# A change to a kernel

A Trainium2 kernel in raw Bass. Each change is traced through the code before it is run; then its result is given, and at the end why.

## The inputs

From the reference program:

~~~python
D_MODEL = 1024
BATCH = 1
SEQ = 1024
DEPTH = 2
DEC_BATCH = 8
DEC_SEQ = 4
PAST_LEN = 2048
PAGE_SIZE = 128
HEAD_DIM = 64
A_HEADS = 4
A_KV_HEADS = 2
IDX_HEADS = 4
IDX_DIM = 64
TOPK_MAX = 256
Q_BLOCK = 128
B_HEADS = 4
B_DK = 64
B_DV = 64
C_HEADS = 4
C_PATTERNS = ((128, 1), (512, 4), (2048, 16))
C_MAX_WINDOW = 2048
D_HEADS = 4
RET_DECAY_BASE = 5.0
ROPE_BASE = 10000.0
LIN_CHUNK = 64
N_BUCKETS = 32
MAX_DISTANCE = 2048
D_FF = -(-8 * D_MODEL // (3 * 256)) * 256
EPS = 1e-6
NEG_BIG = -1e30
F_FLOOR = 1e-30
D_IN = sum(w for _, w in IN_SPLITS)
MIX_WIDTH = (A_HEADS + C_HEADS + D_HEADS) * HEAD_DIM + B_HEADS * B_DV
kernel_name = 'hymba_style_dsa_hgrn2_dilated_retention_step'
F32 = jnp.float32
_drawn_inputs = setup_inputs
def setup_inputs(seed: int = 0) -> dict:
    key = jax.random.key(seed)
    ks = jax.random.split(key, 20)
    n_pages = PAST_LEN // PAGE_SIZE
    n_used = DEC_BATCH * n_pages
    n_pool = n_used + (n_used + 3) // 4
    c_buf = min(C_MAX_WINDOW, PAST_LEN)
    nrm = lambda k, shape, s: s * jax.random.normal(k, shape, F32)
    page_table = jax.random.permutation(ks[7], n_pool)[:n_used].reshape(DEC_BATCH, n_pages).astype(jnp.int32)
    return {
        'x_prompt': nrm(ks[0], (BATCH, SEQ, D_MODEL), 1.0),
        'x_sample': nrm(ks[1], (DEC_BATCH, DEC_SEQ, D_MODEL), 1.0),
        'cache_a_kv': nrm(ks[2], (DEPTH, n_pool, PAGE_SIZE, 2, A_KV_HEADS, HEAD_DIM), 1.0),
        'cache_a_kidx': nrm(ks[3], (DEPTH, n_pool, PAGE_SIZE, IDX_DIM), 1.0),
        'cache_c_kv': nrm(ks[4], (DEPTH, DEC_BATCH, c_buf, 2, C_HEADS, HEAD_DIM), 1.0),
        'state_hgrn': nrm(ks[5], (DEPTH, DEC_BATCH, B_HEADS, B_DK, B_DV), 1.0),
        'state_ret': nrm(ks[6], (DEPTH, DEC_BATCH, D_HEADS, HEAD_DIM, HEAD_DIM), 1.0),
        'page_table': page_table,
        'norm_mix': 1.0 + nrm(ks[8], (DEPTH, D_MODEL), 0.05),
        'w_in': nrm(ks[9], (DEPTH, D_MODEL, D_IN), D_MODEL ** -0.5),
        'hgrn_lb_logits': nrm(ks[10], (DEPTH, B_HEADS * B_DK), 1.0),
        'hgrn_norm': 1.0 + nrm(ks[11], (DEPTH, B_DV), 0.05),
        'rel_bias': nrm(ks[12], (N_BUCKETS, A_HEADS + C_HEADS), 0.1),
        'w_out': nrm(ks[13], (DEPTH, MIX_WIDTH, D_MODEL), MIX_WIDTH ** -0.5),
        'norm_ffn': 1.0 + nrm(ks[14], (DEPTH, D_MODEL), 0.05),
        'w_gate': nrm(ks[15], (DEPTH, D_MODEL, D_FF), D_MODEL ** -0.5),
        'w_up': nrm(ks[16], (DEPTH, D_MODEL, D_FF), D_MODEL ** -0.5),
        'w_down': nrm(ks[17], (DEPTH, D_FF, D_MODEL), D_FF ** -0.5),
        'norm_final': 1.0 + nrm(ks[18], (D_MODEL,), 0.05),
    }
def setup_inputs(seed=0):
    import zlib
    import numpy as np
    out = dict(_drawn_inputs(seed))
    spreads = {}
    factors = {'rel_bias': 4.374}
    for name, (base, spread) in spreads.items():
        noise = np.random.default_rng([zlib.crc32(name.encode()), seed]).standard_normal(out[name].shape)
        drawn = base * np.exp(spread * noise) if base else spread * noise
        out[name] = jnp.asarray(drawn.astype(out[name].dtype))
    for name, factor in factors.items():
        out[name] = (out[name] * factor).astype(out[name].dtype)
    return out
~~~

## The kernel

This version passes the check below. Parts that the changes do not touch are left out, as marked.

~~~python
from contextlib import ExitStack
import math
import numpy as np
import concourse.bass as bass
from concourse import mybir
F32 = mybir.dt.float32
F32R = mybir.dt.float32r
BF16 = mybir.dt.bfloat16
U32 = mybir.dt.uint32
I32 = mybir.dt.int32
ALU = mybir.AluOpType
ACT = mybir.ActivationFunctionType
AX = mybir.AxisListType.X
P = 128
D = 1024
DEPTH = 2
SEQ = 1024
NB, NT = 8, 4
NS = NB * NT
TT = SEQ + NS
KR = D // P
NCH, CW = 3, TT // 3
TILES = SEQ // P
PAST, PAGE, NPAGE, POOL = 2048, 128, 16, 160
E = 64
H = 4
# ... lines 27 to 30 left out
NEG = -1e30
# ... lines 32 to 37 left out
J_A, J_B, J_CV, J_C, J_D, J_OUT, J_GU = 0, 7, 15, 17, 21, 29, 37
# ... lines 39 to 48 left out
C_LM = _take(8 * P)
C_ID = C_LM
# ... lines 51 to 62 left out
XO, MIX, AQ, AV, BI, CR, CV, SC, SS, QZA, WORK = (
    0, 8448, 16896, 20064, 21252, 23556, 27780, 30084, 35332, 34308, 37412)
SQ, VAR = 8448, 16896
BR, WKEY, IQ, RELU, IQZ, IOWN, FLAGS = 0, 6336, 8448, 11616, 13664, 14176, 11616
IKB = [CR, CR + 2048, CR + 4096, BR]
NIK = len(IKB)
# ... lines 69 to 77 stand in the diff
KT = SC
ST, SIN, VB, KTS, ATS = KT + 2048, KT + 3072, KT + 4096, KT + 6144, KT + 6400
DILB, CP, CPT, QZC = 7168, 0, 1024, 2304
CB = [AQ, AQ + 2 * CK, BI]
ROPE, DEC, DR, DV = CR, CR + 2 * TT, AQ, CV
# ... lines 83 to 89 left out
SCO = [0, 384, 896, 1536, 2304, 3200]
def build(nc, xT, wjobs, gains, consts, bits_u, ropet, decays, onehot, linemask, relb, lblog, ptab,
# ... lines 92 to 94 left out
    with ctx:
        def sb(name, shape, dt=F32, stack=ctx):
            return stack.enter_context(nc.sbuf_tensor(name, shape, dt))
# ... lines 98 to 100 left out
            U = sb("U", [P, WORK], F32, once)
# ... lines 102 to 109 left out
        X = U[:, XO:XO + KR * TT].rearrange("p (r t) -> p r t", t=TT)
        CT = sb("CT", [P, NCONST])
        BITU = sb("BITU", [P, 32], U32)
        GN = sb("GN", [P, 2 * KR * DEPTH + KR + DEPTH])
        LBL = sb("LBL", [P, 2, DEPTH])
        LBS = sb("LBS", [P, DEPTH, 2])
# ... lines 116 to 121 stand in the diff
        bline = nc.dram_tensor("bline", (8, LINE), F32, kind="Internal").ap()
        btile = nc.dram_tensor("btile", (8, P, SEQ), F32, kind="Internal").ap()
        bsamp = nc.dram_tensor("bsamp", (8, NT, SW), F32, kind="Internal").ap()
        xres = nc.dram_tensor("xres", (P, KR, TT), F32, kind="Internal").ap()
        bdil = nc.dram_tensor("bdil", (H, NT, CW_KEYS), F32, kind="Internal").ap()
# ... lines 127 to 137 left out
        def sem(name):
# ... lines 139 to 141 left out
        nrm_sq, nrm_sum, nrm_inv, nrm_done = map(sem, ("nrm_sq", "nrm_sum", "nrm_inv", "nrm_done"))
        pj_ps, pj_ev = sem("pj_ps"), sem("pj_ev")
        out_dma, x_out, x_in = sem("out_dma"), sem("x_out"), sem("x_in")
        sc_ps, sc_relu, sc_acc = sem("sc_ps"), sem("sc_relu"), sem("sc_acc")
        iqz0, iqz = sem("iqz0"), sem("iqz")
# ... lines 147 to 154 stand in the diff
        as_k, as_qk, as_max, as_exp, as_dg, as_tr, as_pt, as_v, as_mix = map(
            sem, ("as_k", "as_qk", "as_max", "as_exp", "as_dg", "as_tr", "as_pt", "as_v", "as_mix"))
# ... lines 157 to 164 stand in the diff
            sem, ("g_sin", "g_skv", "g_sst", "g_o", "g_sq", "g_mean", "g_cen", "g_inv", "g_gate", "g_mix"))
        gu_ps, gu_silu, gu_h = sem("gu_ps"), sem("gu_silu"), sem("gu_h")
        w_split, dn_ps, dn_add = sem("w_split"), sem("dn_ps"), sem("dn_add")
        sbias_in = sem("sbias_in")
        def cst(c, n):
            return CT[:, c:c + n]
        ident = cst(C_ID, P)
        def rows(base, n):
            return U[:, base:base + n * TT].rearrange("p (r t) -> p r t", t=TT)
        aq, iq, br, cr, dr = rows(AQ, 3), rows(IQ, 3), rows(BR, 6), rows(CR, 4), rows(DR, 6)
# ... lines 175 to 179 left out
        mixa, mixb, mixc, mixd = (mixall[:, 2 * m:2 * m + 2, :] for m in range(4))
        kld, qed = Hn[:, 4:6, :], Hn[:, 6:8, :]
        scs = [U[:, SC + SCO[i - 2]:SC + SCO[i - 2] + (i + 1) * P] for i in range(2, TILES)]
        ss = U[0:NS, SS:SS + SW]
        def bc(ap, axis, n):
            dims = [list(q) for q in ap.ap]
            dims.insert(axis, [0, n])
# ... lines 187 to 193 stand in the diff
        GMIX, GFFN, HG = sm[:, 66:74], sm[:, 74:82], sm[:, 82:83]
        LB, OML, EPSC = sm[:, 83:85], sm[:, 85:87], sm[:, 90:91]
        SMX, SRS, SRC = sm[:, 87:88], sm[:, 88:89], sm[:, 89:90]
        WSEL = sm[:, 96:128]
# ... lines 198 to 229 left out
        def job_floats(j):
# ... lines 231 to 234 left out
            _, i, n = ffn_place(j)
            return 1024 if i < 2 * n else n * P
        def slot_used(j):
# ... lines 238 to 240 left out
                return wo_ps, 3 * (j - J_OUT + 1)
            p, i, n = ffn_place(j)
# ... lines 243 to 252 stand in the diff
        NB_DVE = 12
        def att_units(k):
            at = (ATT_B, ATT_D)[k]
            return U[:, at:at + 4096].rearrange("p (r a c t) -> p r a c t", r=2, a=2, c=TILES)
        ats = U[0:NS, ATS:ATS + P].rearrange("p (h t) -> p h t", h=H)
# ... lines 258 to 271 left out
        def pages(eng, L, pool_ap, dst, done, n, part=0):
            _, places = nc.values_load_multi_w_load_instructions(
# ... lines 274 to 281 left out
        def _(pool):
            with pool.Fori(0, DEPTH) as L:
                def load(j, n):
                    if j >= NSLOT:
                        pool.wait_ge(*slot_used(j - NSLOT))
# ... lines 287 to 295 stand in the diff
                pool.sem_inc(scrap, 1)
                pool.drain().then_inc(layer_done, 1)
# ... lines 298 to 300 left out
        def _(sp):
# ... lines 302 to 317 left out
            for h in range(H):
                src = bsamp[4 + h]
                sp.dma_start(bdil[h, :, 0:384].rearrange("t (j r) -> t j r", r=4),
                             src[:, 0:1536].rearrange("t (j r) -> t j r", r=16)[:, :, 0:4]).then_inc(line_tab, 16)
                sp.dma_start(bdil[h, :, 384:CW_KEYS], src[:, 1536:SW]).then_inc(line_tab, 16)
            sp.wait_ge(line_tab, 16 * 18)
            with sp.Fori(0, DEPTH) as L:
                outs = [0]
                def lay(a):
                    s = a[bass.ds(L, 1)]
                    return s.rearrange({3: "a p n -> (a p) n", 4: "a p r n -> (a p) r n"}[len(s.shape)])
# ... lines 329 to 339 stand in the diff
                    if n == 3:
                        sp.wait_ge(nrm_done, 3)
                        sp.wait_ge(x_out, 16)
                    pages(sp, L, ikT, IKB[n % NIK], ik_in[n], n, n // NIK * 64)
                sp.wait_ge(pj_ev, 4 * len(PI))
# ... lines 345 to 347 left out
                for n in (0, 2, 1):
                    if n == 1:
                        sp.wait_ge(ss_ps, 1)
                    pages(sp, L, kT_pool, KB[n], kp_in[n], n)
                sp.wait_ge(pj_ev, 4 * (PA[-1] + 1))
                store(lay(akT), aq[:, 2, :])
                sp.wait_ge(pj_ev, 4 * (PC[-1] + 1))
                store(lay(ckTo), cr[:, 2:4, :])
                store(lay(cvP), ncv[:, 0:8, :])
                store(lay(cvS), ncv[0:NS, 8, :])
# ... lines 358 to 360 left out
                for n in (0, 1, 2, 4, 6):
# ... lines 362 to 364 left out
                        sp.wait_ge(as_k, 8)
                    elif n > 2:
# ... lines 367 to 383 stand in the diff
                    sp.dma_start(U[:, CB[n % 3]:CB[n % 3] + 2 * CK],
                                 ckT[bass.ds(L * NB + n, 1)].rearrange("a p n -> (a p) n")).then_inc(kp_in[n % 3], 16)
# ... lines 386 to 392 left out
                sp.wait_ge(out_dma, 144)
                sp.wait_ge(as_mix, 2)
                sp.dma_start(X, xres).then_inc(x_in, 16)
                sp.dma_start(U[:, ROPE:ROPE + 2 * TT], ropet).then_inc(tab_in, 16)
# ... lines 397 to 410 left out
        def _(pe):
# ... lines 412 to 459 left out
            def score_sample():
# ... lines 461 to 473 left out
                for b in range(5):
                    w = 512 if b < 4 else NS
                    m = mm(PS[0:NS, b, 0:w], WSEL, U[:, BR + b * 512:BR + b * 512 + w],
# ... lines 477 to 518 stand in the diff
                for n in range(NB):
                    pe.wait_ge(kp_in[n % 3], 16 * NPAGE * (n // 3 + 1))
                    q = U[:, QZA + n * P:QZA + (n + 1) * P]
# ... lines 522 to 524 left out
                    mm(PS[:, 4, 0:NS], q, aq[:, 2, SEQ:TT], start=n == 0, stop=False).then_inc(as_k, 1)
# ... lines 526 to 533 left out
                pt = SPT
# ... lines 535 to 543 left out
                mm(PS[:, 1, 0:P], na[0:NS, 8, 0:P], U[0:NS, pt + 16 * P:pt + 17 * P], start=True, stop=False,
                   skip_group_check=True)
                for n in range(NB):
                    pe.wait_ge(vp_in[n % 3], 16 * NPAGE * (n // 3 + 1))
                    out = PS[:, 1, 0:P].rearrange("p (h t) -> p h t", h=H)[:, :, n * NT:(n + 1) * NT]
                    for j in range(NPAGE):
                        pj = U[:, pt + j * P:pt + (j + 1) * P].rearrange("p (h t) -> p h t", h=H)
                        o = KB[n % 3] + j * P
                        m = mm(out, U[:, o:o + P], pj[:, :, n * NT:(n + 1) * NT], start=False,
# ... lines 553 to 559 stand in the diff
                    for hp in range(2):
                        q = U[:, QZC + hp * 1152 + n * P:QZC + hp * 1152 + (n + 1) * P]
# ... lines 562 to 565 left out
                        m = mm(PS[:, 1, 384:384 + NS], q, cr[:, 2 + hp, SEQ:TT], start=False, stop=False,
                               skip_group_check=True)
                    m.then_inc(as_k, 1)
                rep = CT[64:80, C_REP:C_REP + P]
                mm(PS[:, 1, 384:384 + NS], CT[0:NS, C_REP:C_REP + P], CT[0:NS, C_SEQM:C_SEQM + NS],
                   start=False, stop=False, skip_group_check=True).then_inc(as_qk, 1)
# ... lines 572 to 575 left out
                mm(PS[:, 1, 384:384 + NS], rep, U[64:80, DILB + CK:DILB + CW_KEYS], start=False, stop=True,
                   skip_group_check=True).then_inc(as_qk, 1)
                pe.wait_ge(as_dg, 2)
                pt = CPT
# ... lines 580 to 586 left out
                for hp in range(2):
                    mm(PS[:, 6 + hp, 0:64], ncv[0:NS, 8, hp * P:(hp + 1) * P],
                       U[0:NS, pt + 7 * P + hp * 64:pt + 7 * P + hp * 64 + 64], start=True, stop=False,
                       skip_group_check=True)
# ... lines 591 to 631 left out
                def values(r):
                    for c in range(TILES):
                        for a in range(2):
                            h = a + 2 * r
                            m = mm(o_at(h, c), nbd[:, c, h * 64:(h + 1) * 64], att[:, r, a, c, :],
                                   start=c % 4 == 0, stop=False, skip_group_check=True)
# ... lines 638 to 773 left out
            with pe.Fori(0, DEPTH) as L:
# ... lines 775 to 782 left out
                def qa(h, o, w):
                    a = (h // 2) * 64
                    return aq[a:a + 64, h % 2, o:o + w]
                def ka(h, o, w):
                    a = (h // 2) * 64
                    return aq[a:a + 64, 2, o:o + w]
# ... lines 789 to 795 stand in the diff
                def qc(h, o, w):
                    a = (h % 2) * 64
                    return cr[a:a + 64, h // 2, o:o + w]
# ... lines 799 to 821 left out
        def _(act):
            def copy(out, in_):
                return act.activation(out, in_, ACT.Copy)
# ... lines 825 to 827 left out
            act.activation(sm[:, 132:136], sm[:, 132:136], ACT.Exp).then_inc(lb_step, 1)
            def norm(k):
                for c in range(NCH):
                    act.activation(U[:, SQ:SQ + KR * TT].rearrange("p (r t) -> p r t", t=TT)[:, :, c * CW:(c + 1) * CW],
                                   X[:, :, c * CW:(c + 1) * CW], ACT.Square).then_inc(nrm_sq, 1)
                for c in range(NCH):
                    act.wait_ge(nrm_sum, k * NCH + c + 1)
                    act.activation(U[:, VAR + c * CW:VAR + (c + 1) * CW], PS[:, c, 0:CW], ACT.Ln, bias=EPSC,
                                   scale=1.0 / D)
                act.drain()
                for c in range(NCH):
                    v = U[:, VAR + c * CW:VAR + (c + 1) * CW]
                    act.activation(v, v, ACT.Exp, scale=-0.5).then_inc(nrm_inv, 1)
            def project(nos):
                for n in nos:
# ... lines 843 to 851 stand in the diff
                            copy(dst[:, 3 * b:3 * b + m, :], PS[:, base + b, 0:m * nc_].rearrange(
                                "p (i c) -> p i c", c=nc_)).then_inc(pj_ev, 1)
                        copy(dst[0:NS, 8, :], PS[0:NS, base + 2, 2 * nc_:3 * nc_]).then_inc(pj_ev, 1)
# ... lines 855 to 869 left out
            def diag_rows(base, h):
                return U[:, base + h * 32:base + h * 32 + 1056].rearrange("p (n c) -> p n c", c=132)[:, :, 0:NT]
            def sample_cols(row):
                return row[:, SEQ:TT].rearrange("p (n t) -> p n t", t=NT)
            def spread_iq():
# ... lines 875 to 880 left out
                for g in range(2):
                    i = copy(U[g * 64:g * 64 + 64, IOWN:IOWN + NS], iq[0:64, 2, SEQ:TT])
                i.then_inc(iqz, 1)
            def spread_q(k):
                act.wait_ge(qz0, k + 1)
# ... lines 886 to 925 stand in the diff
                if k == 0:
                    act.wait_ge(out_dma, 16 * 7)
                act.activation(U[:, src:src + n], PSF[:, 0:n] , ACT.Exp, bias=SMX, scale=E ** -0.5,
                               accum_out=SRS).then_inc(as_exp, 1)
                pt, nbk = (SPT, 5) if k == 0 else (CPT, 2)
                for b in range(nbk):
                    act.wait_ge(as_tr, 5 * k + b + 1)
                    if b == nbk - 1 and k == 0:
                        copy(U[0:NS, pt + 2048:pt + 2176], PS[0:NS, 4, 0:P]).then_inc(as_pt, 1)
                    elif b == nbk - 1:
                        copy(U[:, pt + 512:pt + 896], PS[:, 5, 0:384])
                        copy(U[0:NS, pt + 896:pt + 1024], PS[0:NS, 5, 384:512]).then_inc(as_pt, 1)
                    else:
                        copy(U[:, pt + b * 512:pt + (b + 1) * 512], PS[:, 4 + b, :]).then_inc(as_pt, 1)
# ... lines 940 to 943 left out
                act.wait_ge(as_v, NB * (k + 1))
# ... lines 945 to 951 stand in the diff
            def evict_b():
                att = att_units(0)
                for s in range(NB_DVE, len(STEPS_B)):
                    l, r, _ = STEPS_B[s]
                    w, n = 1 << (l - 1), 1 << (7 - l)
                    act.wait_ge(g_att, s + 1)
                    if s < NB_DVE + 2:
                        act.wait_ge(g_msk, s - 1)
                    prod = PSF[:, 1024 * (s % 3):1024 * (s % 3 + 1)].rearrange("p (g n w) -> p g n w", n=n, w=w)
                    dst = att[:, r].rearrange("p a c t -> p (a c) t")
# ... lines 962 to 964 left out
                    i.then_inc(g_msa, 1)
            def states(k):
# ... lines 967 to 971 left out
                mix = (mixb, mixd)[k]
# ... lines 973 to 1000 left out
            with act.Fori(0, DEPTH) as L:
# ... lines 1002 to 1033 left out
                act.wait_ge(out_dma, 176)
# ... lines 1035 to 1043 left out
        @block.vector
        def _(v):
# ... lines 1046 to 1051 stand in the diff
                   in1=U[0:8, INIT + LINE + q * 436:INIT + LINE + (q + 1) * 436], op=ALU.add).then_inc(line_sb, 1)
            lbm, lbd, lbs = sm[:, 128:130], sm[:, 132:136].rearrange("p (r l) -> p r l", r=2), sm[:, 136:138]
            tt(out=lbm, in0=LBL[:, :, 0], in1=LBL[:, :, 1], op=ALU.max)
            v.drain()
            tt(out=lbd, in0=LBL[:, :, :], in1=bc(lbm, 2, DEPTH), op=ALU.subtract).then_inc(lb_step, 1)
# ... lines 1057 to 1117 left out
            def select():
# ... lines 1119 to 1126 left out
                def step(bit_u, bit_f):
                    stt(out=CAND, in0=THR, scalar=bit_u, in1=SGN, op0=ALU.bitwise_or, op1=ALU.bitwise_xor)
                    v.drain()
                    for s, m, i in blocks:
                        ts(flags[0:m, flag_at[i]:flag_at[i] + s.shape[1]], s, CANDF[0:m, i:i + 1], None, ALU.is_ge, ALU.add,
                           accum_out=CNT[0:m, i:i + 1])
# ... lines 1133 to 1146 left out
                for s, m, i in blocks:
                    ts(flags[0:m, flag_at[i]:flag_at[i] + s.shape[1]], s, THRF[0:m, i:i + 1], None, ALU.is_gt, ALU.add,
                       accum_out=CGT[0:m, i:i + 1])
# ... lines 1150 to 1155 stand in the diff
                    cum = U[0:m, FLAGS + SW // 2:FLAGS + SW // 2 + n]
                    ts(eq, s, THRF[0:m, i:i + 1], None, ALU.is_equal)
                    v.drain()
                    v.tensor_tensor_scan(cum, eq, eq, 0.0, ALU.add, ALU.max)
                    v.drain()
                    stt(out=cum, in0=cum, scalar=NEED[0:m, i:i + 1], in1=eq, op0=ALU.is_le, op1=ALU.mult)
# ... lines 1162 to 1207 stand in the diff
                v.tensor_reduce(SMX, PSF[:, 0:n], AX, ALU.max)
                v.drain()
                ts(SMX, SMX, -E ** -0.5, None, ALU.mult).then_inc(as_max, 1)
# ... lines 1211 to 1213 left out
                ts(DG(0), ident, SRC, None, ALU.mult).then_inc(as_dg, 1)
            def add_out():
                v.wait_ge(x_in, 16)
                for m in range(KR):
                    for c in range(NCH):
# ... lines 1219 to 1221 left out
                        tt(out=xx, in0=PS[:, u % 6, 0:CW], in1=xx, op=ALU.add).then_inc(wo_add, 1)
# ... lines 1223 to 1263 left out
            def gla_b():
                q = br[:, 0:2, :]
                att = att_units(0)
                def mask(l, rows_, groups):
                    m = CT[0:rows_, C_LM + l * P:C_LM + l * P + rows_].bitcast(I32)
# ... lines 1269 to 1278 stand in the diff
                    v.copy_predicated(cols.rearrange("p g (n s w) -> p g n s w", s=2, w=w)[:, :, :, 1, :],
                                      mask(l, P, 16),
                                      PSF[:, 1024 * (s % 3):1024 * (s % 3 + 1)].rearrange(
                                          "p (g n w) -> p g n w", g=16, w=w)).then_inc(g_msk, 1)
                def update(l, r):
# ... lines 1284 to 1287 left out
                    tt(out=ks[:, :, 0, :], in0=ks[:, :, 0, :], in1=bc(b[:, 1::2], 2, w), op=ALU.mult
                       ).then_inc(g_z, 1)
                def sample_levels():
                    for l, o, n in ((0, 0, NS), (1, 64, 16), (2, 96, 16)):
                        if l:
                            v.drain()
                        for a in range(2):
                            prod = PS[0:NS, 6 + a, o:o + 2 * n].rearrange("p (r t) -> p r t", r=2)
                            if l == 0:
                                v.copy_predicated(ats[:, a::2, :], bc(CT[0:NS, C_ID:C_ID + NS].bitcast(I32), 1, 2), prod)
                                continue
                            w = 1 << (l - 1)
                            i = v.copy_predicated(
# ... lines 1301 to 1307 stand in the diff
                for l in range(1, 8):
# ... lines 1309 to 1315 stand in the diff
                        continue
                    if r == 0:
                        v.drain()
                    v.wait_ge(g_att, s + 1)
# ... lines 1320 to 1475 left out
    lg = np.log1p(-np.exp2(-(5.0 + np.arange(H))))
    tok = np.arange(NS)
    ts, tt = tok[:, None], tok[None]
# ... lines 1479 to 1532 left out
def _layout(inp):
    f = np.float32
    W = np.zeros((DEPTH, NJOBS, P, SLOT), f)
    w_in = inp["w_in"].reshape(DEPTH, KR, P, -1)
    for j0, cols in _columns().items():
# ... lines 1538 to 1544 stand in the diff
        for r in range(FR):
            W[:, J_GU + r // PART * PJ + 2 * (r % PART) + b, :, 0:1024] = g[:, r]
    wd = inp["w_down"].reshape(DEPTH, FR, P, KR, P).transpose(0, 3, 2, 1, 4)
# ... lines 1548 to 1579 left out
    inp = {k: np.asarray(a) for k, a in inputs.items()}
# ... lines 1581 to 1598 left out
    sp = lambda a: a.reshape(DEPTH, 2, E, 2, E).transpose(0, 3, 1, 2, 4).reshape(DEPTH, 1, H, E, E)
# ... lines 1600 to 1604 left out
~~~

## The check

Each version is built for the chip and then run in the instruction-level simulator with its race detector on. The run must end, and the outputs must be finite and agree with the reference within bounds. A version can fail by a data race, a semaphore race, a deadlock, NaN or inf, wrong values, a read of memory that it has not written, or a refusal by the build. The simulator fills memory that was never written with NaN and refuses most reads of bytes that still belong to an earlier tile. The race detector takes semaphore waits and drains, with what follows from them, as order. Queue order serves between TensorE's matmuls and transposes, except in the row-tile case below; on another engine it does not order a compute instruction's write after an earlier compute instruction's read, whatever the distance. It also counts as data races, when nothing orders them, two engines on one PSUM bank and 32-partition quadrant, reads included; two matmuls from different row tiles of one tiling mode into one bank and quadrant; and two Pool instructions in which different Q7 cores both read or both write the same 16 partitions, the cores being counted from each operand's start partition. A wait on an engine's compute instruction covers its earlier compute instructions. Most reads of SBUF or PSUM bytes last written under another tensor's name are refused, padding included.

## Change 1, to the kernel above

~~~diff
--- before.py
+++ after.py
@@ -69,9 +69,12 @@
 HALF = PAST // 2
 KB = [WKEY, MIX, 14848]
 SP, SPT = 10560, 12672
-LOGITS = [[10560, 11584, 12608], [0, 1024, 2048]]
-BIAS = [WKEY, 3072]
-PTS = [[13632, 14656], [5120, 6144]]
+LOG = [10560, SC]
+PTB = [14656, SC + 4096]
+OSB = [QZA, SC + 6144]
+BIAS = [[WKEY, SS], [0, 2048]]
+PAIRS = [((0, 2), (1, 3)), ((0, 1), (2, 3))]
+MTMP = 10560
 QF, KG, TB, ATT_B, ATT_D = AQ, AQ + 2 * TT, WKEY, 12672, AQ
 ZB = AQ
 TW = [0, 528, 264, 128, 64, 32, 16, 8]
@@ -116,6 +119,7 @@
         sm = sb("sm", [P, 160])
         smu = sb("smu", [P, 32], U32)
         dgt = sb("dgt", [P, 2, P])
+        idb = sb("idb", [P, P], BF16)
         PT = sb("PT", [1, NB * NPAGE], I32)
         PS = ctx.enter_context(nc.psum_tensor("PS", [P, 8, 512], F32))
         PSF = PS[:, :, :].rearrange("p b n -> p (b n)")
@@ -147,8 +151,8 @@
         ik_in = [sem(f"ik_in{i}") for i in range(NB)]
         ss_ps, ss_relu, ss_wsel, ss_sum, ss_done = map(sem, ("ss_ps", "ss_relu", "ss_wsel", "ss_sum", "ss_done"))
         bi_in = [sem("bi_in0"), sem("bi_in1")]
-        at_qk, at_add, at_max, at_exp, at_dg, at_tr, at_pt, at_pv, at_o = map(
-            sem, ("at_qk", "at_add", "at_max", "at_exp", "at_dg", "at_tr", "at_pt", "at_pv", "at_o"))
+        at_qk, at_add, at_exp, at_rc, at_tr, at_pt, at_pv, at_os, at_ot, at_mix = map(
+            sem, ("at_qk", "at_add", "at_exp", "at_rc", "at_tr", "at_pt", "at_pv", "at_os", "at_ot", "at_mix"))
         qz0, qz = sem("qz0"), sem("qz")
         kp_in = [sem("kp_in0"), sem("kp_in1"), sem("kp_in2")]
         vp_in = [sem("vp_in0"), sem("vp_in1"), sem("vp_in2")]
@@ -157,8 +161,8 @@
         wo_ps, wo_add = sem("wo_ps"), sem("wo_add")
         tab_in, st_in = sem("tab_in"), sem("st_in")
         g_act, g_rot, g_rotd = sem("g_act"), sem("g_rot"), sem("g_rotd")
-        g_zero, g_qf, g_z, g_att, g_msk, g_msa, g_sat = map(
-            sem, ("g_zero", "g_qf", "g_z", "g_att", "g_msk", "g_msa", "g_sat"))
+        g_qf, g_z, g_att, g_msk, g_msa, g_sat = map(
+            sem, ("g_qf", "g_z", "g_att", "g_msk", "g_msa", "g_sat"))
         g_ready, g_tr, g_kn, g_kv, g_s, g_in, g_vb = map(
             sem, ("g_ready", "g_tr", "g_kn", "g_kv", "g_s", "g_in", "g_vb"))
         g_sin, g_skv, g_sst, g_o, g_sq, g_mean, g_cen, g_inv, g_gate, g_mix = map(
@@ -187,7 +191,7 @@
             return bass.AP(ap.tensor, ap.offset, dims)
         def DG(u):
             return dgt[:, u % 2, :]
-        MX, RS, RC = sm[:, 0:2], sm[:, 2:4], sm[:, 4:6]
+        MX, RS, RC = sm[:, 140:144], sm[:, 144:148], sm[:, 148:152]
         WQ = sm[:, 8:44].rearrange("p (i h) -> p i h", h=4)
         WCOL = sm[:, 44:45]
         CNT, NEED, CGT = sm[:, 45:52], sm[:, 52:59], sm[:, 59:66]
@@ -243,10 +247,15 @@
             if i < 2 * n:
                 return gu_ps, 3 * PART * p + 3 * (i // 2 + 1)
             return dn_ps, 3 * KR * p + 3 * (i - 2 * n) + 3
-        UNITS = [(h, i) for h in range(H) for i in range(TILES)]
-        GRP = [(i + 4) // 4 for _, i in UNITS]
-        GT = [sum(GRP[:u]) for u in range(len(UNITS) + 1)]
-        NU, NG = len(UNITS), GT[-1]
+        UNITS = [(p, i) for p in range(2) for i in range(TILES)]
+        GROUPS = [(u, hh, g) for u, (_, i) in enumerate(UNITS) for hh in range(2) for g in range((i + 4) // 4)]
+        NU, NG = len(UNITS), len(GROUPS)
+        GT = [sum(1 for q in GROUPS if q[0] < u) for u in range(NU + 1)]
+        def mine(u):
+            return [(n, hh, g) for n, (w, hh, g) in enumerate(GROUPS) if w == u]
+        def selected(i):
+            o = SC + SCO[(i - 3) % 6]
+            return U[:, o:o + (i + 1) * (P // 2)].bitcast(BF16)
         STEPS_B = [(0, r, half) for r in range(2) for half in range(2)] + [
             (l, r, 0) for l in range(1, 8) for r in range(2)]
         STEPS_D = STEPS_B[0:4]
@@ -287,9 +296,6 @@
                     pool.dma_start(slot(j, n), wjobs[bass.ds(L * NJOBS + j, 1), :, 0:n].rearrange(
                         "a p n -> (a p) n")).then_inc(w_in[j % NSLOT], 16)
                 for j in range(NJOBS):
-                    if j == J_D + 4:
-                        pool.wait_ge(at_o, NU)
-                        pool.memset(U[:, ATT_B:ATT_B + 4096], 0.0).then_inc(g_zero, 1)
                     load(j, job_floats(j))
                 for i in range(NSLOT):
                     pool.wait_ge(w_in[i], L * SLOT_SUM[i] + SLOT_SUM[i])
@@ -329,11 +335,11 @@
                 def store(dst, src):
                     sp.dma_start(dst, src).then_inc(out_dma, 16)
                     outs[0] += 1
-                def bias_tile(h, at, buf, uses):
-                    if h >= 2:
-                        sp.wait_ge(at_add, uses + 8 * (h - 1))
-                    sp.dma_start(U[:, buf + (h % 2) * SEQ:buf + (h % 2 + 1) * SEQ],
-                                 btile[at]).then_inc(bi_in[h % 2], 16)
+                def bias_tiles(k):
+                    for p in range(2):
+                        for hh, h in enumerate(PAIRS[k][p]):
+                            o = BIAS[k][p] + hh * SEQ
+                            sp.dma_start(U[:, o:o + SEQ], btile[4 * k + h]).then_inc(bi_in[p], 16)
                 sp.dma_start(xres, X).then_inc(x_out, 16)
                 sp.dma_start(U[32:48, SS:SS + SW], bsamp[0:4].rearrange("h t s -> (h t) s")).then_inc(sbias_in, 16)
                 for n in (0, 1, 2, 4, 5, 6, 3, 7):
@@ -367,17 +373,15 @@
                         sp.wait_ge(as_v, n - 2)
                     pages(sp, L, v_pool, KB[n % 3], vp_in[n % 3], n)
                 sp.wait_ge(as_v, 7)
-                for h in range(H):
-                    bias_tile(h, h, BIAS[0], 0)
-                sp.wait_ge(at_o, NU)
+                bias_tiles(0)
+                sp.wait_ge(at_mix, NU)
                 sp.dma_start(U[:, SIN:SIN + 1024], lay(sh)).then_inc(st_in, 16)
                 sp.wait_ge(g_sst, 1)
                 store(lay(hgP), U[:, ST + 7 * P:ST + 8 * P])
                 store(lay(hgS), U[:, SIN:SIN + 1024])
                 sp.wait_ge(g_mix, 1)
                 sp.dma_start(U[64:80, DILB:DILB + CW_KEYS], bdil.rearrange("h t s -> (h t) s")).then_inc(sbias_in, 16)
-                for h in range(H):
-                    bias_tile(h, 4 + h, BIAS[1], NU)
+                bias_tiles(1)
                 for n in range(NB):
                     if n >= 3:
                         sp.wait_ge(as_k, NB + n - 2)
@@ -477,42 +481,63 @@
                            start=True, stop=True)
                 m.then_inc(ss_sum, 1)
             def attend(k, q_at, k_at, v_at):
-                lg, pt = LOGITS[k], PTS[k]
-                for s in range(-1, NU + 2):
-                    if s + 1 < NU:
-                        u = s + 1
-                        h, i = UNITS[u]
-                        n = (i + 1) * P
-                        if u >= 2:
-                            pe.wait_ge(at_add, k * NU + u - 1)
+                def scores(s):
+                    p, i = UNITS[s]
+                    n = (i + 1) * P
+                    masked = k == 0 and i >= 2
+                    if k * NU + s >= 1:
+                        pe.wait_ge(at_add, 2 * (k * NU + s))
+                    for o in range(0, n, 512):
+                        w = min(512, n - o)
+                        for hh, h in enumerate(PAIRS[k][p]):
+                            m = mm(PS[:, 2 * hh + o // 512, 0:w], q_at(h, i * P, P), k_at(h, o, w),
+                                   start=True, stop=not masked)
+                    if masked:
                         for o in range(0, n, 512):
                             w = min(512, n - o)
-                            m = mm(PS[:, 2 * (u % 2) + o // 512, 0:w], q_at(h, i * P, P), k_at(h, o, w),
-                                   start=True, stop=True)
-                        m.then_inc(at_qk, 1)
-                    if 1 <= s <= NU:
-                        u = s - 1
-                        h, i = UNITS[u]
-                        pe.wait_ge(at_dg, k * NU + u + 1)
-                        for g in range(GRP[u]):
-                            G = GT[u] + g
-                            if k * NG + G >= 2:
-                                pe.wait_ge(at_pt, k * NG + G - 1)
-                            for j in range(4 * g, min(4 * g + 4, i + 1)):
-                                m = pe.transpose(PS[:, 4 + G % 2, (j % 4) * P:(j % 4 + 1) * P],
-                                                 U[:, lg[u % 3] + j * P:lg[u % 3] + (j + 1) * P], ident)
-                            m.then_inc(at_tr, 1)
-                    if s >= 2:
-                        u = s - 2
-                        h, i = UNITS[u]
-                        a = (h % 2) * 64
-                        pe.wait_ge(at_pt, k * NG + GT[u + 1])
-                        if k * NU + u >= 2:
-                            pe.wait_ge(at_o, k * NU + u - 1)
-                        for j in range(i + 1):
-                            m = mm(PS[a:a + 64, 6 + u % 2, 0:P], v_at(h, j),
-                                   U[:, pt[u % 2] + j * P:pt[u % 2] + (j + 1) * P], start=j == 0, stop=j == i)
-                        m.then_inc(at_pv, 1)
+                            for hh in range(2):
+                                m = mm(PS[:, 2 * hh + o // 512, 0:w], idb[:, :], selected(i)[:, o:o + w],
+                                       start=False, stop=True)
+                    m.then_inc(at_qk, 1)
+                def values(u):
+                    p, i = UNITS[u]
+                    pe.wait_ge(at_pt, k * NG + GT[u + 1])
+                    if k * NU + u >= 1:
+                        pe.wait_ge(at_os, k * NU + u)
+                    for n, hh, g in mine(u):
+                        h = PAIRS[k][p][hh]
+                        for j in range(4 * g, min(4 * g + 4, i + 1)):
+                            o = PTB[k] + ((k * NG + n) % 4) * 512 + (j % 4) * P
+                            m = mm(PS[:, 6, hh * 64:hh * 64 + 64], U[:, o:o + P], v_at(h, j), start=j == 0, stop=j == i,
+                                   skip_group_check=True)
+                    m.then_inc(at_pv, 1)
+                def turn(u):
+                    _, i = UNITS[u]
+                    lg = LOG[k] + (u % 2) * 2048
+                    for n, hh, g in mine(u):
+                        pe.wait_ge(at_exp, 2 * (k * NU + u) + hh + 1)
+                        G = k * NG + n
+                        if G >= 2:
+                            pe.wait_ge(at_pt, G - 1)
+                        for j in range(4 * g, min(4 * g + 4, i + 1)):
+                            o = lg + hh * SEQ + j * P
+                            m = pe.transpose(PS[:, 4 + G % 2, (j % 4) * P:(j % 4 + 1) * P], U[:, o:o + P], ident)
+                        m.then_inc(at_tr, 1)
+                def heads(u):
+                    pe.wait_ge(at_os, k * NU + u + 1)
+                    if k * NU + u >= 1:
+                        pe.wait_ge(at_mix, k * NU + u)
+                    o = OSB[k] + (u % 2) * P
+                    pe.transpose(PS[:, 7, 0:P], U[:, o:o + P], ident).then_inc(at_ot, 1)
+                for s in range(NU + 3):
+                    if s < NU:
+                        scores(s)
+                    if 2 <= s < NU + 2:
+                        values(s - 2)
+                    if 1 <= s < NU + 1:
+                        turn(s - 1)
+                    if s >= 3:
+                        heads(s - 3)
             def sample_a():
                 pe.wait_ge(pj_ev, 4 * (PC[-1] + 1))
                 pe.wait_ge(qz, 1)
@@ -553,7 +578,7 @@
                                stop=j == NPAGE - 1, skip_group_check=True)
                     m.then_inc(as_v, 1)
             def sample_c():
-                pe.wait_ge(at_o, 2 * NU)
+                pe.wait_ge(at_mix, 2 * NU)
                 pe.wait_ge(qz, 2)
                 for n in range(NB):
                     pe.wait_ge(kp_in[n % 3], 16 * NPAGE * (3, 3, 2)[n % 3] + 16 * (n // 3 + 1))
@@ -789,7 +814,7 @@
                 sample_a()
                 pe.wait_ge(as_mix, 1)
                 attend(0, qa, ka, lambda h, j: na[:, j, (h // 2) * 64:(h // 2) * 64 + 64])
-                pe.wait_ge(at_o, NU)
+                pe.wait_ge(at_mix, NU)
                 gla(0, STEPS_B)
                 head_mean(0, rows(ZB, 2), (g_sq, 1), g_mean, 1)
                 pe.wait_ge(g_inv, 1)
@@ -843,9 +868,11 @@
                     j, kind, dst, nc_ = proj[n]
                     act.wait_ge(pj_ps, n + 1)
                     base = (n % 2) * 3
+                    scale = E ** -0.5 if j in (J_A + 4, J_A + 5, J_C, J_C + 1) else 1.0
                     if kind == "T":
                         for c in range(NCH):
-                            copy(dst[:, c * CW:(c + 1) * CW], PS[:, base + c, 0:CW]).then_inc(pj_ev, 1 + (c == 2))
+                            act.activation(dst[:, c * CW:(c + 1) * CW], PS[:, base + c, 0:CW], ACT.Copy, scale=scale
+                                           ).then_inc(pj_ev, 1 + (c == 2))
                     else:
                         for b in range(NCH):
                             m = 3 if b < 2 else 2
@@ -886,40 +913,40 @@
                 for h in range(H):
                     if k == 0:
                         a = (h // 2) * 64
-                        i = copy(diag_rows(QZA, h)[a:a + 64], sample_cols(aq[:, h % 2, :])[a:a + 64])
+                        dst, src = diag_rows(QZA, h)[a:a + 64], sample_cols(aq[:, h % 2, :])[a:a + 64]
                     else:
                         a = (h % 2) * 64
-                        i = copy(diag_rows(QZC + 1152 * (h // 2), h)[a:a + 64],
-                                 sample_cols(cr[:, h // 2, :])[a:a + 64])
+                        dst, src = diag_rows(QZC + 1152 * (h // 2), h)[a:a + 64], sample_cols(cr[:, h // 2, :])[a:a + 64]
+                    i = act.activation(dst, src, ACT.Copy, scale=E ** 0.5)
                 i.then_inc(qz, 1)
             def attend(k):
-                lg, pt = LOGITS[k], PTS[k]
-                for s in range(NU + 2):
+                mix = (mixa, mixc)[k]
+                for s in range(NU + 3):
                     if s < NU:
-                        h, i = UNITS[s]
+                        _, i = UNITS[s]
                         n = (i + 1) * P
-                        act.wait_ge(at_max, k * NU + s + 1)
-                        l = U[:, lg[s % 3]:lg[s % 3] + n]
-                        act.activation(l, l, ACT.Exp, bias=MX[:, s % 2:s % 2 + 1],
-                                       accum_out=RS[:, s % 2:s % 2 + 1]).then_inc(at_exp, 1)
-                    if 1 <= s <= NU:
-                        u = s - 1
-                        h, i = UNITS[u]
-                        if u >= 2:
-                            act.wait_ge(at_pv, k * NU + u - 1)
-                        for g in range(GRP[u]):
-                            G = GT[u] + g
-                            act.wait_ge(at_tr, k * NG + G + 1)
-                            w = P * (min(4 * g + 4, i + 1) - 4 * g)
-                            copy(U[:, pt[u % 2] + g * 512:pt[u % 2] + g * 512 + w], PS[:, 4 + G % 2, 0:w]
-                                 ).then_inc(at_pt, 1)
-                    if s >= 2:
+                        for hh in range(2):
+                            act.wait_ge(at_add, 2 * (k * NU + s) + hh + 1)
+                            o = LOG[k] + (s % 2) * 2048 + hh * SEQ
+                            x = 2 * (s % 2) + hh
+                            act.activation(U[:, o:o + n], U[:, o:o + n], ACT.Exp, bias=MX[:, x:x + 1], scale=-1.0,
+                                           accum_out=RS[:, x:x + 1]).then_inc(at_exp, 1)
+                    if 2 <= s < NU + 2:
                         u = s - 2
-                        h, i = UNITS[u]
-                        a = (h % 2) * 64
                         act.wait_ge(at_pv, k * NU + u + 1)
-                        copy((mixa, mixc)[k][a:a + 64, h // 2, i * P:(i + 1) * P], PS[a:a + 64, 6 + u % 2, 0:P]
-                             ).then_inc(at_o, 1)
+                        act.wait_ge(at_rc, k * NU + u + 1)
+                        if k * NU + u >= 2:
+                            act.wait_ge(at_ot, k * NU + u - 1)
+                        for hh in range(2):
+                            o = OSB[k] + (u % 2) * P + hh * 64
+                            x = 2 * (u % 2) + hh
+                            m = act.activation(U[:, o:o + 64], PS[:, 6, hh * 64:hh * 64 + 64], ACT.Copy, scale=RC[:, x:x + 1])
+                        m.then_inc(at_os, 1)
+                    if s >= 3:
+                        u = s - 3
+                        p, i = UNITS[u]
+                        act.wait_ge(at_ot, k * NU + u + 1)
+                        copy(mix[:, p, i * P:(i + 1) * P], PS[:, 7, 0:P]).then_inc(at_mix, 1)
             def sample(L, k):
                 src, n = (SP, SW) if k == 0 else (CP, CW_KEYS)
                 act.wait_ge(as_max, k + 1)
@@ -945,7 +972,7 @@
                 for h in range(H):
                     r, a = h // 2, (h % 2) * 64
                     if k == 0:
-                        i = copy(mixa[a:a + 64, r, SEQ:TT], PS[r * 64:r * 64 + 64, 1, h * NS:(h + 1) * NS])
+                        i = copy(mixa[r * 64:r * 64 + 64, h % 2, SEQ:TT], PS[r * 64:r * 64 + 64, 1, h * NS:(h + 1) * NS])
                     else:
                         i = copy(mixc[a:a + 64, r, SEQ:TT], PS[a:a + 64, 6 + r, (h % 2) * NS:(h % 2 + 1) * NS])
                 i.then_inc(as_mix, 1)
@@ -1046,6 +1073,7 @@
             tt, ts, stt = v.tensor_tensor, v.tensor_scalar, v.scalar_tensor_tensor
             v.memset(EPSC, EPS)
             v.wait_ge(init_in, 9 * 16)
+            v.tensor_copy(idb[:, :], ident)
             for q in range(5):
                 v.wait_ge(line_ps, q + 1)
                 tt(out=U[0:8, INIT + 3 * LINE + q * 436:INIT + 3 * LINE + (q + 1) * 436], in0=PS[0:8, q, 0:436],
@@ -1150,6 +1178,8 @@
                 v.drain()
                 ts(NEED, CGT, -1.0, float(TOPK), ALU.mult, ALU.add)
                 v.drain()
+                v.wait_ge(out_dma, 48)
+                first = U[:, MTMP:MTMP + 192].bitcast(BF16)
                 for s, m, i in blocks:
                     n = s.shape[1]
                     eq = junk[0:m, 0:n]
@@ -1162,46 +1192,52 @@
                     v.drain()
                     stt(out=s, in0=s, scalar=THRF[0:m, i:i + 1], in1=cum, op0=ALU.is_gt, op1=ALU.add)
                     v.drain()
-                    ts(s, s, -1.0, -NEG, ALU.add, ALU.mult)
-                v.drain()
+                    if i == 0:
+                        ts(first, s, -1.0, -NEG, ALU.add, ALU.mult)
+                    else:
+                        ts(selected(i + 2) if i < 6 else s, s, -1.0, -NEG, ALU.add, ALU.mult)
+                v.drain()
+                v.tensor_copy(selected(2), first)
                 v.memset(CNT, 0.0).then_inc(ss_done, 1)
             def attend(k):
-                lg, bi = LOGITS[k], BIAS[k]
-                def diagonal(u):
-                    v.wait_ge(at_exp, k * NU + u + 1)
-                    v.reciprocal(RC[:, u % 2:u % 2 + 1], RS[:, u % 2:u % 2 + 1])
-                    v.drain()
-                    n = (UNITS[u][1] + 1) * P
-                    l = U[:, lg[u % 3]:lg[u % 3] + n]
-                    ts(l, l, RC[:, u % 2:u % 2 + 1], None, ALU.mult).then_inc(at_dg, 1)
+                if k == 1:
+                    v.wait_ge(out_dma, 144)
                 for s in range(NU + 1):
                     if s < NU:
-                        h, i = UNITS[s]
+                        p, i = UNITS[s]
                         n = (i + 1) * P
                         if i == 0:
-                            v.wait_ge(bi_in[h % 2], 16 * (2 * k + h // 2 + 1))
+                            v.wait_ge(bi_in[p], 32 * (k + 1))
                         v.wait_ge(at_qk, k * NU + s + 1)
-                        if s >= 3:
-                            v.wait_ge(at_tr, k * NG + GT[s - 2])
-                        l = U[:, lg[s % 3]:lg[s % 3] + n]
-                        o = 1024 * (s % 2)
-                        stt(out=l, in0=PSF[:, o:o + n], scalar=E ** -0.5,
-                            in1=U[:, bi + (h % 2) * SEQ + SEQ - n:bi + (h % 2) * SEQ + SEQ],
-                            op0=ALU.mult, op1=ALU.add).then_inc(at_add, 1)
-                        v.drain()
-                        if k == 0 and i >= 2:
-                            tt(out=l, in0=l, in1=scs[i - 2], op=ALU.add)
-                            v.drain()
-                        v.tensor_reduce(MX[:, s % 2:s % 2 + 1], l, AX, ALU.max)
-                        v.drain()
-                        ts(MX[:, s % 2:s % 2 + 1], MX[:, s % 2:s % 2 + 1], -1.0, None, ALU.mult).then_inc(at_max, 1)
+                        if s >= 2:
+                            v.wait_ge(at_tr, k * NG + GT[s - 1])
+                        for hh in range(2):
+                            o = LOG[k] + (s % 2) * 2048 + hh * SEQ
+                            b = BIAS[k][p] + (hh + 1) * SEQ
+                            x = 2 * (s % 2) + hh
+                            v.tensor_tensor_reduce(out=U[:, o:o + n], in0=PSF[:, 1024 * hh:1024 * hh + n],
+                                                   in1=U[:, b - n:b], scale=-1.0, scalar=3.0e38, op0=ALU.add,
+                                                   op1=ALU.min, accum_out=MX[:, x:x + 1]).then_inc(at_add, 1)
                     if s >= 1:
-                        diagonal(s - 1)
+                        u = s - 1
+                        x = 2 * (u % 2)
+                        v.wait_ge(at_exp, 2 * (k * NU + u) + 2)
+                        if k * NU + u >= 2:
+                            v.wait_ge(at_os, k * NU + u - 1)
+                        v.reciprocal(RC[:, x:x + 2], RS[:, x:x + 2]).then_inc(at_rc, 1)
+                        for n, hh, g in mine(u):
+                            G = k * NG + n
+                            w = P * (min(4 * g + 4, UNITS[u][1] + 1) - 4 * g)
+                            v.wait_ge(at_tr, G + 1)
+                            if G >= 4:
+                                v.wait_ge(at_pv, ((G - 4) // NG) * NU + GROUPS[(G - 4) % NG][0] + 1)
+                            o = PTB[k] + (G % 4) * 512
+                            v.tensor_copy(U[:, o:o + w], PS[:, 4 + G % 2, 0:w]).then_inc(at_pt, 1)
             def sample(k):
                 if k == 0:
                     n = SW
                 else:
-                    v.wait_ge(at_o, 2 * NU)
+                    v.wait_ge(at_mix, 2 * NU)
                     v.memset(U[:, QZC:QZC + 2304], 0.0).then_inc(qz0, 1)
                     n = CW_KEYS
                 v.wait_ge(as_qk, 2 * k + 1)
@@ -1269,10 +1305,9 @@
                     return bc(queries(m, l), 1, groups)
                 def diagonal(s, r, half):
                     v.wait_ge(g_att, s + 1)
-                    v.copy_predicated(att[:, r, :, 4 * half:4 * half + 4, :],
-                                      bc(bc(cst(C_ID, P).bitcast(I32), 1, 4), 1, 2),
-                                      PSF[:, 1024 * (s % 3):1024 * (s % 3 + 1)].rearrange(
-                                          "p (a c t) -> p a c t", a=2, c=4)).then_inc(g_msk, 1)
+                    tt(out=att[:, r, :, 4 * half:4 * half + 4, :],
+                       in0=PSF[:, 1024 * (s % 3):1024 * (s % 3 + 1)].rearrange("p (a c t) -> p a c t", a=2, c=4),
+                       in1=bc(bc(cst(C_ID, P), 1, 4), 1, 2), op=ALU.mult).then_inc(g_msk, 1)
                 def level(s, l, r):
                     cols = att[:, r].rearrange("p a c t -> p (a c) t")
                     w = 1 << (l - 1)
@@ -1301,7 +1336,7 @@
                                 ats[:, a::2, :].rearrange("p h (n s w) -> p h n s w", s=2, w=w)[:, :, :, 1, :],
                                 mask(l, NS, 2), prod.rearrange("p r (n w) -> p r n w", w=w))
                     i.then_inc(g_sat, 1)
-                v.wait_ge(at_o, NU)
+                v.wait_ge(at_mix, NU)
                 ts(kg, f0, -1.0, 1.0, ALU.mult, ALU.add).then_inc(g_ready, 1)
                 v.memset(U[0:NS, ATS:ATS + P], 0.0)
                 tt(out=qf, in0=q, in1=f0, op=ALU.mult).then_inc(g_qf, 1)
@@ -1309,7 +1344,6 @@
                     b = blk[l - 1][:, :, 0:2 * TW[l]]
                     tt(out=blk[l], in0=b[:, :, 0::2], in1=b[:, :, 1::2], op=ALU.mult)
                     v.drain()
-                v.wait_ge(g_zero, 1)
                 for s, (l, r, half) in enumerate(STEPS_B):
                     if l == 0:
                         diagonal(s, r, half)
@@ -1538,7 +1572,8 @@
         for q, c in enumerate(cols):
             part = w_in[:, :, :, c].transpose(0, 2, 1, 3)
             W[:, j0 + q, :, 0:KR * len(c)] = part.reshape(DEPTH, P, KR * len(c))
-    w_out = inp["w_out"].reshape(DEPTH, KR, P, KR, P).transpose(0, 3, 2, 1, 4)
+    turned = np.r_[0:64, 128:192, 64:128, 192:D]
+    w_out = inp["w_out"][:, turned].reshape(DEPTH, KR, P, KR, P).transpose(0, 3, 2, 1, 4)
     W[:, J_OUT:J_OUT + KR, :, 0:1024] = w_out.reshape(DEPTH, KR, P, 1024)
     for b, name in enumerate(("w_gate", "w_up")):
         g = inp[name].reshape(DEPTH, KR, P, FR, P).transpose(0, 3, 2, 1, 4).reshape(DEPTH, FR, P, 1024)
~~~

### Trace

1. Hunks in order.
- New maps: LOG, PTB, OSB, BIAS, PAIRS, MTMP. `idb` is bf16 [P,P].
- Semaphores: at_max, at_dg and at_o go; at_rc, at_os, at_ot and at_mix come; g_zero goes.
- MX, RS and RC move to sm 140..151.
- UNITS become head pairs (16 per branch), with GROUPS and `selected(i)` (bf16 masks in SC).
- Pool's memset of ATT_B goes. SP loads biases by pair.
- PE attend: scores in banks 0-3, transposes in 4-5, values in 6, head turn in 7.
- ACT: q scaled at projection and unscaled in spread_q; attend rewritten; sample mixa placement changed.
- DVE: idb copy; select packs masks behind `v.wait_ge(out_dma, 48)`; attend uses tensor_tensor_reduce; the gla diagonal is a multiply.
- w_out rows permuted.

2. Are the maps disjoint? Branch 0: LOG 10560..14656, PTB 14656..16704, below AQ at 16896. OSB is 34308..34564, and SC+4224 = 34308, so the masks end there. BIAS is 6336..8384 and 35332..37380, under WORK 37412. Branch 1: LOG 30084..34180, PTB 34180..36228, OSB 36228..36484, BIAS 0..4096. No overlap inside a branch.

3. Can the bias DMA hit V pages? Slot 0 (WKEY) last holds n=6, and `sp.wait_ge(as_v, 7)` covers its use. SS was consumed before the sample exponentials. Closed. In branch 1 SIN lies in 33156..34180, inside LOG; `v.wait_ge(out_dma, 144)` precedes the first write. The nine stores up to hgS make 144, and the later two come after this attention, so that count is exact.

4. Handshake, first trips. PE scores(0) incs at_qk to 1. DVE adds both heads, at_add 2; ACT exps, at_exp 2. PE scores(1) waits at_add 2, then turn(0) waits at_exp 1 and 2. DVE step 1 adds unit 1, then waits at_exp 2, writes RC, waits at_tr 1 and copies. PE step 2: scores(2) waits at_add 4; values(0) waits at_pt 2; turn(1). ACT step 2: exp(2), then at_pv 1 and at_rc 1, at_os 1. PE step 3: values(1) waits at_os 1; heads(0) waits at_os 1; ACT step 3 waits at_ot 1, at_mix 1. No circle.

5. Middle, unit 5: four groups. The DVE copy of G waits for the values unit of G-4, which is unit 4 here. PE issues values(4) in step 6 before turn(5) in the same step. values(4) needs at_os 4, from ACT step 5. It resolves. Last: s=18 heads(15) waits at_os 16 from ACT step 17, and at_mix 15 from ACT step 17. Resolves. Branch 1 starts with scores waiting at_add 32, already met.

6. Small buffers. MX slot s%2 is rewritten at unit s after DVE waited at_exp for unit s-2. RS is rewritten by ACT after at_add of unit s, behind the reciprocal of s-2 on DVE. RC is rewritten after at_os u-1. LOG is rewritten after at_tr GT[s-1], which covers units up to s-2. OSB waits at_ot u-1. All hold.

7. PSUM. The two heads of a pair contract on partitions 0..63 and 64..127, different row tiles, but write banks 0-1 and 2-3. Values put head hh at columns hh*64 of bank 6. The second head's start clears the bank's bits after the first head's chain is finished, which the Trainium skill's PSUM page says leaves data alone. Fine.

8. Arithmetic. The reduce writes -(logit) and its minimum, which is -max; `scale=-1.0` with bias MX gives exp(x-max). q carries 1/8, and spread_q multiplies by 8, both powers of two. The mask (s-1)*1e30 goes through a bf16 identity and yields 0 or about -1e30. Branch 0 rows are (0,2) and (1,3); `turned` and the sample copy agree. The in0 operand is the only PSUM tensor input.

9. Removed zeroing. Does ATT_B hold unwritten data? The diagonal multiply writes both halves for both r, so off-diagonals become 0 times a score without decay factors. Waits on g_zero went with its increment.

10. Mask packing. selected(3) goes to SCO[0], the space of the block before it; selected(7) to SCO[4]. Each fits: (i+1)*64 ≤ i*128. Block 0 goes to `first` and later to SCO[5]. This needs ascending block order; the lines that build `blocks` are left out. Drains inside each trip separate the previous block's reads from the write. PE reads the masks after as_mix 1, downstream of DVE.

11. `first` lies at 10560..10752, which is row 2 of iq (8448 + 2*1056), the index key of the first tokens. An SP store probably reads it, hence `v.wait_ge(out_dma, 48)`. Which increments can make 48? Every `store` adds 16 to the one semaphore out_dma. Printed after the pj_ev PI wait are akT, ckTo, cvP and cvS; the ACT wait at 16*7 shows seven stores before the hgrn ones. Up to three others stand in omitted lines.

12. Two readings. If three stores precede akT, 48 should mean those three; akT follows once `sp.wait_ge(pj_ev, 4 * (PA[-1] + 1))` passes, and no printed SP wait is on out_dma. If fewer precede, the third store is akT or ckTo, and cvP is issued directly after ckTo with no wait. Either way a later store can be in flight while DVE waits.

13. Does anything hold the later store until DVE passes? The printed gates are ss_ps and pj_ev, from PE and ACT, not the selection's end. The Trainium skill's DMA page says completion is not FIFO per issuing engine and that a wait on a semaphore shared by DMAs in flight can be filled by another DMA's increments. So 48 can be reached with the key store incomplete. The older waits at 112, 144 and 176 each cover everything issued so far, so they lack this flaw. An unseen ACT wait could still gate it.

14. Weighing: handshakes, maps and arithmetic close. The partial count 48 on out_dma is the one open place; different increments can meet it. It is expected to be reported as a semaphore race, ahead of the resulting data race on 10560. The residual doubt is the omitted gating.

Verdict before the run: it fails with a semaphore race (chance of passing: 36 in 100).

### Result

The version failed with a semaphore race.

~~~text
SemaphoreRace: DVE (I-14930) waits for semaphore $119 out_dma >= 48, which can be met by SP (I-3083) (incremented it to 16), SP (I-3088) (incremented it to 32), SP (I-3093) (incremented it to 48) and also by SP (I-3877) (incremented it to 80), SP (I-3882) (incremented it to 96), SP (I-3887) (incremented it to 112): on hardware the wait may pass after either.
~~~

## Trying a fix

Steps 12 and 13 found it: DVE's `out_dma >= 48` counts SP's increments to 16, 32 and 48, but those to 80, 96 and 112 can fill it. The later stores must follow that wait or the increments that it counts; holding SP on `ss_done` before akT should supply the first.

~~~diff
--- before.py
+++ after.py
@@ -356,4 +356,5 @@
                         sp.wait_ge(ss_ps, 1)
                     pages(sp, L, kT_pool, KB[n], kp_in[n], n)
+                sp.wait_ge(ss_done, 1)
                 sp.wait_ge(pj_ev, 4 * (PA[-1] + 1))
                 store(lay(akT), aq[:, 2, :])
~~~

`ss_done` is incremented after DVE's wait for 48, so every store from akT onwards is ordered after that wait. The K pages for n = 0, 2 and 1 are already issued, and the selection likely needs no later SP work, so no circle should form. The risks are a left-out wait that ties these stores to the selection, and a second fault that this report hid, in the rewritten attention or its values. Together they weigh moderately against a likely pass. Chance of passing: 66 in 100.

The patched version failed with a semaphore race.

~~~text
SemaphoreRace: DVE (I-14931) waits for semaphore $119 out_dma >= 48, which can be met by SP (I-3083) (incremented it to 16), SP (I-3088) (incremented it to 32), SP (I-3093) (incremented it to 48) and also by SP (I-3878) (incremented it to 80), SP (I-3883) (incremented it to 96), SP (I-3888) (incremented it to 112): on hardware the wait may pass after either.
~~~

### A second try, on top of the first

The run shows that the first patch fell short. The message is unchanged but for instruction numbers: SP's increments to 80, 96 and 112 can still meet DVE's `out_dma >= 48`. The added wait for `ss_done` at 1 therefore did not place them after it; a left-out line likely raises that semaphore earlier. Three stores make 48, while ckTo, cvP and cvS can supply 48 as well. The wait exists only because `MTMP` puts `first` at 10560, on row 2 of `iq`. A repair can free `first` from these stores. A count of 112 would tie the selection to later projections. `dgt` holds 256 floats per partition, `first` needs 192, and its next printed writer is the sample's `DG(0)`. With `first` there, the wait can go.

~~~diff
--- before.py
+++ after.py
@@ -75,5 +75,4 @@
 BIAS = [[WKEY, SS], [0, 2048]]
 PAIRS = [((0, 2), (1, 3)), ((0, 1), (2, 3))]
-MTMP = 10560
 QF, KG, TB, ATT_B, ATT_D = AQ, AQ + 2 * TT, WKEY, 12672, AQ
 ZB = AQ
@@ -356,5 +355,4 @@
                         sp.wait_ge(ss_ps, 1)
                     pages(sp, L, kT_pool, KB[n], kp_in[n], n)
-                sp.wait_ge(ss_done, 1)
                 sp.wait_ge(pj_ev, 4 * (PA[-1] + 1))
                 store(lay(akT), aq[:, 2, :])
@@ -1180,6 +1178,5 @@
                 ts(NEED, CGT, -1.0, float(TOPK), ALU.mult, ALU.add)
                 v.drain()
-                v.wait_ge(out_dma, 48)
-                first = U[:, MTMP:MTMP + 192].bitcast(BF16)
+                first = dgt[:, :, :].rearrange("p a n -> p (a n)")[:, 0:192].bitcast(BF16)
                 for s, m, i in blocks:
                     n = s.shape[1]
~~~

The ambiguous wait disappears, and no store reads `dgt`, so the key store needs no order against `first`. Any scoring matmul that read `DG` likely feeds the sums that the selection has already waited for, and drains lie between the copy of `first` and the sample's write of `DG(0)`. The risks are a left-out use of `dgt` during the selection and a fault in the rewritten attention that the early report hid. A pass is somewhat more likely than not. Chance of passing: 70 in 100.

The patched version passed the check.

The run confirms that without the wait for 48 and with `first` in `dgt` the check passes; the patched version was not run on a chip. This cures the fault: no printed store reads the new place, and SP keeps its order. That no left-out line needs `dgt` during the selection rests on the passing check, not on printed code. It gives up only the scratch at 10560. In the first forecast, "every store from akT onwards is ordered after that wait" is false, as its run shows. An earlier raise of `ss_done` is a guess at left-out lines.

## Why change 1 failed

A wait for a partial count on a semaphore shared by several DMAs is sound only when each increment that it does not count is ordered after the wait or after the increments that it counts. The message shows that SP's increments to 80, 96 and 112 are ordered after neither, and the DMA page says that increments of DMAs in flight on a shared semaphore can fill such a count. Before the change no printed line of `select` wrote 10560; the sample exponentials did, behind ACT's wait for `16 * 7`. A chip could be harmed: an early store likely still reads that row, though no run shows the corruption.

The trace in hindsight. The forecast was right, and by the real cause. Steps 11 to 13 decided it.

Step 2 is false in "so the masks end there". The fp32 score blocks end at SC+4224 = 34308. The packed masks end at SC+3200+192 = 33476, so the disjointness still holds.

Step 12 is false in "no printed SP wait is on out_dma". `sp.wait_ge(out_dma, 144)` is printed, but it comes after these stores and cannot gate them.

With the four printed stores making 64 to 112, the result settles that three stores precede `akT` and that no unseen wait puts the increments to 80, 96 and 112 in a safe order. Steps 11 to 13 rested partly on left-out lines for the store count, the reader of 10560 and the gating, and step 10 for the order of `blocks`. The data race of step 14 was not run separately. The patched version passed with the rewritten attention, so the check found no second fault behind the first.

To carry over. When a change adds a wait for a partial count on a semaphore shared by several DMAs, check that each increment which the wait does not count is ordered either after the wait or after the increments that it counts.
